# A change to a kernel

A Trainium2 kernel in Tile. Each change is traced through the code before it is run; then its result is given, and at the end why.

## The inputs

From the reference program:

~~~python
D_MODEL = 1024
BATCH = 1
SEQ = 512
DEPTH = 2
GRID_W = 64
CTX_LEN = 256
N_MIXERS = 2
N_ATTN_LAYERS = (DEPTH + N_MIXERS - 1) // N_MIXERS
N_RET_LAYERS = DEPTH // N_MIXERS
HEAD_DIM = 64
N_HEADS = D_MODEL // HEAD_DIM
N_KV_HEADS = N_HEADS // 4
GQA_GROUP = N_HEADS // N_KV_HEADS
WINDOW = 128
ATTN_BLOCK = 128
ATTN_PROJ = (N_HEADS + 2 * N_KV_HEADS) * HEAD_DIM
RET_HEADS = D_MODEL // 256
RET_QK_DIM = D_MODEL // RET_HEADS
RET_V_DIM = 2 * D_MODEL // RET_HEADS
RET_VWIDTH = 2 * D_MODEL
RET_CHUNK = 128
RET_PROJ = 2 * D_MODEL + 2 * RET_VWIDTH
D_FF = -(-8 * D_MODEL // (3 * 256)) * 256
ROPE_BASE = 10000.0
EPS = 1e-6
NEG_INF = -1e30
kernel_name = 'hybrid_swa_sink_retention_dit'
_drawn_inputs = setup_inputs
def setup_inputs(seed: int = 0) -> dict:
    key = jax.random.key(seed)
    ks = jax.random.split(key, 19)
    f32 = jnp.float32
    def nrm(k, shape, scale):
        return jax.random.normal(k, shape, f32) * scale
    gamma = 1.0 - 2.0 ** (-5.0 - np.arange(RET_HEADS))
    decay_init = jnp.asarray(np.log(gamma / (1.0 - gamma)), dtype=f32)
    return {
        'x': nrm(ks[0], (BATCH, SEQ, D_MODEL), 1.0),
        'c': nrm(ks[1], (BATCH, D_MODEL), 1.0),
        'ctx': nrm(ks[2], (BATCH, CTX_LEN, D_MODEL), 1.0),
        'c_ctx': nrm(ks[3], (D_MODEL,), 1.0),
        'ada_w': nrm(ks[4], (DEPTH, D_MODEL, 6 * D_MODEL), 0.5 * D_MODEL ** -0.5),
        'ada_b': nrm(ks[5], (DEPTH, 6 * D_MODEL), 0.02),
        'norm1_g': 1.0 + nrm(ks[6], (DEPTH, D_MODEL), 0.02),
        'norm2_g': 1.0 + nrm(ks[7], (DEPTH, D_MODEL), 0.02),
        'ffn_w_in': nrm(ks[8], (DEPTH, D_MODEL, 2 * D_FF), D_MODEL ** -0.5),
        'ffn_w_out': nrm(ks[9], (DEPTH, D_FF, D_MODEL), D_FF ** -0.5),
        'attn_w_qkv': nrm(ks[10], (N_ATTN_LAYERS, D_MODEL, ATTN_PROJ), D_MODEL ** -0.5),
        'attn_q_norm': 1.0 + nrm(ks[11], (N_ATTN_LAYERS, HEAD_DIM), 0.02),
        'attn_k_norm': 1.0 + nrm(ks[12], (N_ATTN_LAYERS, HEAD_DIM), 0.02),
        'attn_sink': nrm(ks[13], (N_ATTN_LAYERS, N_HEADS), 0.5),
        'attn_w_o': nrm(ks[14], (N_ATTN_LAYERS, N_HEADS * HEAD_DIM, D_MODEL), (N_HEADS * HEAD_DIM) ** -0.5),
        'ret_w_qkvg': nrm(ks[15], (N_RET_LAYERS, D_MODEL, RET_PROJ), D_MODEL ** -0.5),
        'ret_decay_logit': decay_init[None, None, :] + nrm(ks[16], (N_RET_LAYERS, 2, RET_HEADS), 0.01),
        'ret_gn_g': 1.0 + nrm(ks[17], (N_RET_LAYERS, RET_VWIDTH), 0.02),
        'ret_w_o': nrm(ks[18], (N_RET_LAYERS, RET_VWIDTH, D_MODEL), RET_VWIDTH ** -0.5),
    }
def setup_inputs(seed=0):
    import zlib
    import numpy as np
    out = dict(_drawn_inputs(seed))
    spreads = {}
    factors = {'norm1_g': 7.681,
     'norm2_g': 6.412,
     'attn_q_norm': 8.0,
     'attn_k_norm': 8.0,
     'attn_sink': 8.0,
     'ret_gn_g': 8.0}
    for name, (base, spread) in spreads.items():
        noise = np.random.default_rng([zlib.crc32(name.encode()), seed]).standard_normal(out[name].shape)
        drawn = base * np.exp(spread * noise) if base else spread * noise
        out[name] = jnp.asarray(drawn.astype(out[name].dtype))
    for name, factor in factors.items():
        out[name] = (out[name] * factor).astype(out[name].dtype)
    return out
~~~

## The kernel

This version passes the check below. Parts that the changes do not touch are left out, as marked.

~~~python
import math
from contextlib import ExitStack
import concourse.bass as bass
import concourse.tile as tile
from concourse import mybir
from concourse._compat import with_exitstack
F32 = mybir.dt.float32
F32R = mybir.dt.float32r
BF16 = mybir.dt.bfloat16
AF = mybir.ActivationFunctionType
ALU = mybir.AluOpType
P = 128
D = 1024
KT = D // P
# ... lines 15 to 42 left out
def dit_kernel(ctx, tc, xT, cT, crow, small, consts, masks, tabs0, tabs1, jtab, adaQ, adaN, adaT, wst, out):
    nc = tc.nc
    mult, add, sub = ALU.mult, ALU.add, ALU.subtract
# ... lines 46 to 50 left out
    rp = ctx.enter_context(tc.tile_pool(name="rp", bufs=1, reuse_waits="tile"))
    psJ = ctx.enter_context(tc.tile_pool(name="psJ", bufs=1, reuse_waits="tile", space=PSUM))
    def T(pool, cols, tag, bufs, dt=F32):
        return pool.tile([P, cols], dt, tag=tag, bufs=bufs, name=tag)
    def pj(n=512):
# ... lines 56 to 75 left out
    def after(ins, others):
        for o in others:
            tc.add_manual_dep(ins.ins, o.ins.name, order, reason="table set turn")
# ... lines 79 to 83 left out
        ins = nc.scalar.activation(*args, **kw)
# ... lines 85 to 88 left out
        ins = nc.scalar.activation(out_, in_, AF.Silu)
# ... lines 90 to 96 left out
    def w_raw(pool=None, bufs=2):
        raw = T(pool or rp, 1024, "wraw", bufs)
        nc.sync.dma_start(raw, wst[wpos[0]])
        wpos[0] += 1
        return raw
    def w_parts(pool, own=2):
        bufs = own
# ... lines 104 to 109 left out
    def next_w(pool, own=2, raw=None, behind=(), low=()):
        raw = raw or w_raw()
        hi, lo = w_parts(pool, own)
        after(nc.scalar.copy(hi, raw), behind)
        after(nc.vector.tensor_tensor(lo, raw, hi, op=sub), low)
        return hi, lo
    def mm3(o, w, x, first, last, behind=()):
        whi, wlo = w
        xhi, xlo = x
        after(nc.tensor.matmul(o, whi, xhi, start=first, stop=False), behind)
# ... lines 120 to 125 left out
        for k in range(KT):
            for w, o in zip(ws, os):
                ins = mm3(o, (w[0][:, k * P:(k + 1) * P], w[1][:, k * P:(k + 1) * P]), hs[k], k == 0, k == KT - 1)
            if k == at and between:
                between([ins])
    def split(t, hi, lo):
        nc.scalar.copy(hi, t)
        return nc.vector.tensor_tensor(lo, t, hi, op=sub)
    def load_stream(s, first=0, end=KT):
        res = []
        if s == 0:
            for k in range(KT):
                t = T(rp, 512, "res", 12)
                nc.sync.dma_start(t, xT[:, k, :])
                res.append(t)
        else:
            for k in range(first, end, 2):
                t = T(rp, 512, "res", 12)
                nc.sync.dma_start(t.rearrange("p (a n) -> p a n", a=2), cT[:, k:k + 2, :])
                res += [t[:, 0:SC], t[:, SC:2 * SC]]
        return res
    def t_sq(n):
        return T(rp, 512, "sq", 2)[:, :n]
    def t_hn(n):
        return T(rp, 512, "hn", 2)[:, :n]
    def t_y(s):
        return T(rp, NTOK[s], f"y{s}", 1)
    def neg_half_rstd(y, z, tot, count):
        first = lnexp(y, tot, AF.Ln, scale=1.0 / count, bias=eps)
        lnexp(y, y, AF.Exp, scale=-0.5)
        square = nc.scalar.activation(z, y, AF.Square, scale=0.5 / math.sqrt(count))
        nc.vector.scalar_tensor_tensor(z, tot, count * EPS, z, add, mult)
        nc.vector.scalar_tensor_tensor(y, z, -0.75, y, add, mult)
        return first, square
    ssq = [None, None]
    def add_square(s, k, t, c=slice(None), eng=nc.vector, tmp=t_sq, fresh=True):
        if k == 0:
            if fresh:
                ssq[s] = t_y(s)
            return nc.scalar.activation(ssq[s][:, c], t[:, c], AF.Square)
        sq = tmp(NTOK[s])[:, c]
        ins = nc.scalar.activation(sq, t[:, c], AF.Square)
        eng.tensor_tensor(ssq[s][:, c], ssq[s][:, c], sq, op=add)
        return ins
    def rms(s, c=slice(None), bank=pj, behind=()):
        y = ssq[s][:, c]
        n = y.shape[1]
        tot = bank()[:, :n]
        after(nc.tensor.matmul(tot, ones, y, start=True, stop=True), behind)
        return neg_half_rstd(y, t_sq(n), tot, D)
    hpool = [None]
    def t_h(s):
        return T(hpool[0], 512, ("h", "hc")[s], (16, 8)[s], F32R)
    def off_grid(pool, cols):
        nc.gpsimd.memset(T(pool, cols, "off%d" % cols, 1), 0.0)
    def h_tiles(s):
        hi = t_h(s)
        if s == 0:
            return hi, t_h(s)
        return hi[:, 0:SC], hi[:, SC:2 * SC]
    def modulate(l, s, which, k, res, h, c=slice(None), t=None, behind=()):
        y = ssq[s][:, c]
        if t is None:
            t = t_hn(y.shape[1])
        after(nc.vector.scalar_tensor_tensor(t, res[k][:, c], acol[l, s, which][:, k:k + 1], y, mult, mult), behind)
        hi, lo = h[0][:, c], h[1][:, c]
        b = mods[l, s][:, 3 * which, k:k + 1]
        nc.scalar.activation(hi, t, AF.Identity, bias=b)
        return nc.vector.scalar_tensor_tensor(lo, t, b, hi, add, sub)
    def norm_mod(l, s, which, res):
        h = []
        for k in range(KT):
            h.append(h_tiles(s))
            last = modulate(l, s, which, k, res, h[k])
        return h, last
    def gated_add(s, l, part, d, o, res):
        return nc.vector.scalar_tensor_tensor(res[d], o, mods[l, s][:, part, d:d + 1], res[d], mult, add)
    def cond_rows(pool):
        cr = T(pool, 2048, "crow", 1)
        nc.sync.dma_start(cr, crow.broadcast_to([P, 2048]))
        for i in range(2):
            silu(cr[:, i * 1024:(i + 1) * 1024], cr[:, i * 1024:(i + 1) * 1024])
        return cr
    tiled = []
    def ada_tile(l, part, d, streams, cr, behind, room, w=None):
        j = part * 8 + d
        if w is None:
            w = T(room, 1024, "adaw", 1 if l else 3)
        (nc.gpsimd if l else nc.sync).dma_start(w, adaT[l, j])
        for s in streams:
            junk = T(rp, 1024, "y0", 1, BF16) if l else T(room, 1024, "junk", 1, BF16)
            tiled.append(nc.vector.tensor_tensor_reduce(junk, w, cr[:, s * 1024:(s + 1) * 1024], 1.0,
                                                 sm_t[:, C_ADAB + l * 48 + j:C_ADAB + l * 48 + j + 1], mult, add,
                                                        mods[l, s][:, part, d:d + 1]))
            after(tiled[-1], behind)
    A = ExitStack()
    psA = A.enter_context(tc.tile_pool(name="psA", bufs=1, reuse_waits="tile", space=PSUM))
    hpool[0] = A.enter_context(tc.tile_pool(name="hA", bufs=1, reuse_waits="tile", side="right"))
    pT = lambda: T(psA, 512, "pT", 2)
    pO = lambda: T(psA, 512, "pO", 1)
    def cond_columns(pool):
        t = T(pool, 256, "ccol", 1).rearrange("p (k c) -> p k c", c=32)
        nc.vector.memset(t, 0.0)
        silu(t[:, :, 0:2], sm_t[:, C_C:C_C + 16].rearrange("p (k s) -> p k s", s=2))
        return t
    ccol = cond_columns(hpool[0])
    ln_exp_turn()
    def unit_load(u):
        w = []
        for kk in range(4):
            w.append(T(st_p, 1024, "adan", 8))
            nc.sync.dma_start(w[kk], adaN[u, kk])
        return [t[:, a * 512:(a + 1) * 512] for t in w for a in range(2)]
    def ada_unit(u, w, bank=pT, ccol=ccol):
        part, d0 = u // 2, u % 2 * 4
        o = bank()[:, 0:P]
        for k in range(KT):
            for j in range(4):
                nc.tensor.matmul(o[32 * j:32 * j + 32, :], ccol[:, k, :], w[k][:, j * P:(j + 1) * P],
                                 start=k == 0, stop=k == KT - 1)
        rows = t_sq(P)
        nc.scalar.copy(rows, o)
        def finish():
            t = bank()[:, 0:P]
            nc.tensor.transpose(t, rows, ident)
            tv = t.rearrange("p (j c) -> p c j", c=32)
            for s in range(2):
                nc.vector.tensor_tensor(mods[0, s][:, part, d0:d0 + 4], tv[:, s, :],
                                        sm_t[:, C_ADAB + 4 * u:C_ADAB + 4 * u + 4], op=add)
        return finish
    def ada_quarter_load(q):
        w = [T(st_p, 1024, "adan", 8) for _ in range(4)]
        for i in (2, 3, 0, 1):
            nc.sync.dma_start(w[i], adaQ[q, i // 2, i % 2])
        return w
    def quarter_product(o, w, part):
        for k2 in range(4):
            for j in range(4):
                k = 2 * k2 + j // 2
                c0 = (k % 4) * 256 + j % 2 * P
                nc.tensor.matmul(o[32 * j:32 * j + 32, part * P:(part + 1) * P], ccol[:, k, :],
                                 w[2 * part + k // 4][:, c0:c0 + P], start=k2 == 0, stop=k2 == 3)
    def quarter_columns(q, t, s, parts=(0, 1)):
        tv = t.rearrange("p (f h d c) -> p c h f d", f=2, h=2, d=2)
        bias = sm_t[:, C_ADAB:C_ADAB + 16].rearrange("p (f d) -> p f d", f=2)[:, :, 2 * q:2 * q + 2]
        f = slice(parts[0], parts[-1] + 1)
        col = mods[0, s][:, f, 2 * q:2 * q + 2]
        nc.vector.tensor_tensor(col, tv[:, s, 0, f], bias[:, f], op=add)
        nc.vector.tensor_tensor(col, tv[:, s, 1, f], col, op=add)
        if 1 in parts:
            fold_gain(0, s, 0, 2 * q, 2 * q + 2)
    def ada_quarter(q, w, copy, scale_fill, shift_fill, middle=None):
        o, t = pT()[:, 0:256], pT()[:, 0:256]
        scales, shifts = (T(st_p, P, "rows", 2) for _ in range(2))
        quarter_product(o, w, 1)
        copy(scales, o[:, P:])
        scale_fill()
        nc.tensor.transpose(t[:, P:], scales, ident)
        quarter_columns(q, t, 0, (1,))
        if middle:
            middle()
        quarter_product(o, w, 0)
        nc.scalar.copy(shifts, o[:, 0:P])
        shift_fill()
        nc.tensor.transpose(t[:, 0:P], shifts, ident)
        return lambda: quarter_columns(q, t, 0, (0,)), lambda: quarter_columns(q, t, 1)
    AK = ExitStack()
    akv = AK.enter_context(tc.tile_pool(name="akv", bufs=1, reuse_waits="tile"))
    psS = ExitStack()
# ... lines 295 to 297 left out
    h, raw = [[], []], []
# ... lines 299 to 302 left out
    def raw_cols(i, c):
        return raw[i][:, c] if i < 2 else raw[i][c.start // 512][:, c.start % 512:c.start % 512 + c.stop - c.start]
# ... lines 305 to 308 left out
    def low(i, c):
# ... lines 310 to 313 left out
    raw = [T(rp, 1024, "wraw", 2) for _ in range(2)]
    raw += [key_room(), key_room()]
# ... lines 316 to 384 left out
    def values(s, q, tiles=None):
# ... lines 386 to 399 left out
    def key_room_w(raw=None, behind=()):
        if raw is None:
            raw = w_raw()
            raw = raw[:, 0:512], raw[:, 512:1024]
        hi, lo = [], []
        for c in range(2):
            hi.append(T(akv, 512, "k", 8, F32R))
            lo.append(T(akv, 512, "k", 8, F32R))
            after(nc.scalar.copy(hi[c], raw[c]), behind)
            nc.vector.tensor_tensor(lo[c], raw[c], hi[c], op=sub)
# ... lines 410 to 439 left out
    with tc.manual_schedule(engines={mybir.EngineType.PE, mybir.EngineType.DVE, mybir.EngineType.Activation}):
# ... lines 441 to 452 left out
        hidden0(0, 0, 1, between=(lambda: low(0, quarters[0]), lambda: low(1, quarters[0])), shifts=c0)
# ... lines 454 to 456 left out
        low(2, HEAD)
# ... lines 458 to 462 left out
        hidden0(0, 2, 3, between=(lambda: low(0, quarters[1]), lambda: low(1, quarters[1])), shifts=c0, at=1)
        c1()
        high(2, BACK)
        low(2, BACK)
# ... lines 467 to 469 left out
        low(0, quarters[2])
        low(1, quarters[2])
# ... lines 472 to 481 left out
        low(3, HEAD)
        keys(0, 2)
        hidden0(1, 0, 1)
        low(0, quarters[3])
        low(1, quarters[3])
# ... lines 487 to 497 left out
        low(3, BACK)
# ... lines 499 to 511 left out
    with tc.manual_schedule(engines={mybir.EngineType.PE}):
# ... lines 513 to 520 left out
        ends.pop()()
# ... lines 522 to 525 left out
        ends.pop()()
# ... lines 527 to 541 left out
    def make_q(j, w=None, raw=None, behind=()):
        w = w or cut(next_w(None, 0, raw, behind, behind))
# ... lines 544 to 657 left out
        def turn(self, kis, heads, eng, behind=()):
# ... lines 659 to 711 left out
    for piece in make_q(1, raw=q_raw[1], behind=[key_last[1]]):
# ... lines 713 to 716 left out
    streams = []
    def load_streams():
        context = load_stream(1)
        streams.extend(((0, load_stream(0)), (1, context)))
# ... lines 721 to 739 left out
    def last_room_w():
        raw, lo = w_raw(), T(akv, 1024, "rope0", 1, F32R)
        hi = [T(akv, 512, "k", 8, F32R) for _ in range(2)]
        for c in range(2):
            cs = slice(512 * c, 512 * c + 512)
            after(nc.scalar.copy(hi[c], raw[:, cs]), copied[-1:])
            nc.vector.tensor_tensor(lo[:, cs], raw[:, cs], hi[c], op=sub)
        return [(hi[k // 4][:, k % 4 * P:k % 4 * P + P], lo[:, k * P:k * P + P]) for k in range(KT)]
    def out_part(s, d, k0, k1, bank=pj):
# ... lines 749 to 754 left out
        ins = gated_add(s, 0, 2, d, begun[s, d], streams[s][1])
        add_square(s, d, streams[s][1][d])
# ... lines 757 to 764 left out
    def unit_half():
        u, c, w = halves.pop()
# ... lines 767 to 782 left out
    end = lambda: ends.pop(0)()
# ... lines 784 to 803 left out
        behind = ()
# ... lines 805 to 822 left out
    PLAIN, ADA_FROM = 2, 4
# ... lines 824 to 830 left out
    (_, xr), (_, cres) = streams
# ... lines 832 to 853 left out
    F = ExitStack()
    psF = F.enter_context(tc.tile_pool(name="psF", bufs=1, reuse_waits="tile", space=PSUM))
    Q = ExitStack()
    hq = Q.enter_context(tc.tile_pool(name="hq", bufs=1, reuse_waits="tile", side="right"))
    fp = F.enter_context(tc.tile_pool(name="fp", bufs=1, reuse_waits="tile"))
# ... lines 859 to 862 left out
    tm = [fp32[k % 4][:, k // 4 * WIDE:(k // 4 + 1) * WIDE] for k in range(KT)]
    A = {(k, 0): parts(T(ep, 768, "aq", 8, F32R)) for k in range(KT)}
    A.update({(k, 1): parts(quarter()) for k in range(KT)})
    def latent_shape(w):
        h1 = THIRDS[0]
        for k in range(KT):
            t, b, (hi, lo) = tm[k], mods[0, 0][:, 3, k:k + 1], A[k, 0]
            nc.vector.scalar_tensor_tensor(t[:, 0:SX], xr[k], acol[0, 0, 1][:, k:k + 1], ssq[0], mult, mult)
            shaped.append((nc.scalar.activation(hi, t[:, h1], AF.Identity, bias=b),
                           nc.vector.scalar_tensor_tensor(lo, t[:, h1], b, hi, add, sub)))
            if k == 0:
                w.append(next_w(fp, 1))
    shaped, context_scaled = [], []
    def context_shape(behind):
        rms(1, behind=behind)
        for k in range(KT):
            for s, c in ((0, slice(384, SX)), (1, slice(SX, WIDE))):
                t = tm[k][:, c]
                if s:
                    context_scaled.append(nc.vector.scalar_tensor_tensor(t, cres[k], acol[0, 1, 1][:, k:k + 1], ssq[1],
                                                                         mult, mult))
                after(nc.scalar.activation(t, t, AF.Identity, bias=mods[0, s][:, 3, k:k + 1]), shaped[min(k + 2, KT - 1)][:1])
            split(tm[k][:, THIRDS[1]], *A[k, 1])
    park = T(fp, 2048, "crow", 1)
    def token_sums():
        h1, h2 = THIRDS
        for k in range(4):
            t1, t2 = tm[k], tm[k + 4]
            b1, b2 = (mods[0, 0][:, 3, i:i + 1] for i in (k, k + 4))
            stt = nc.vector.scalar_tensor_tensor
            nc.vector.tensor_tensor(t2[:, h2], t1[:, h2], t2[:, h2], op=add)
            stt(t1[:, h2], t1[:, h1], b1, t1[:, h2], add, sub)
            stt(t1[:, h1], t2[:, h2], b1, t1[:, h1], sub, sub)
            stt(park[:, k * 384:(k + 1) * 384], t2[:, h1], b2, t1[:, h1], add, sub)
            for n, t in ((1, t2[:, h2]), (3, t1[:, h2]), (2, t1[:, h1])):
                hi, lo = S[n, k] = parts(quarter())
                ins = nc.scalar.copy(hi, t)
                if n == 3:
                    thirds.append(ins)
                nc.vector.tensor_tensor(lo, t, hi, op=sub)
    def last_sum():
        for k in range(4):
            S[4, k] = parts(quarter())
            split(park[:, k * 384:(k + 1) * 384], *S[4, k])
    S, thirds = {}, []
    operand = {"11": lambda k: A[k, 0], "12": lambda k: A[k + 4, 0], "22": lambda k: A[k + 4, 1],
               **{n: (lambda k, n=n: S[n, k]) for n in (1, 2, 3, 4)}}
    def new_act():
        return T(ep, 2 * WIDE, "act", 5, F32R)
    def finish_half(a, i, t, up):
        nc.vector.tensor_tensor(t, t, up, op=mult)
        c = THIRDS[i]
        rounded[0] = nc.scalar.copy(a[:, c], t)
        return nc.vector.tensor_tensor(a[:, c.start + WIDE:c.stop + WIDE], t, a[:, c], op=sub)
    def project_half(w, i, tag):
        o = bank(tag)
        project(w, [A[k, i] for k in range(KT)], o)
        return o
    def gate_half(w, i):
        t = t_hn(384)
        silu(t, project_half(w, i, "X"))
        return t
    def plain(w, ts=()):
        a = new_act()
        ts = [*ts, *(gate_half(w[0], i) for i in range(len(ts), 2))]
        for i in range(2):
            finish_half(a, i, ts[i], project_half(w[1], i, "Y"))
        return a
    def first_two(w, w1):
        a, ts = new_act(), []
        for i in range(2):
            X, Y = bank("X"), bank("Y")
            project_pair(w, [A[k, i] for k in range(KT)], (X, Y), None if i else context_shape)
            t = t_sq(384)
            silu(t, X)
            finish_half(a, i, t, Y)
            if i == 0:
                ts.append(gate_half(w1[0], 0))
                w1.append(spare_w(context_scaled[3:4], context_scaled[3:4]))
        return a, plain(w1, ts)
# ... lines 943 to 951 stand in the diff
        l_, r_ = slice(0, 512), slice(512, 1024)
        b11 = w_parts(fp, 1)
        after(nc.scalar.copy(b11[0], g), copied_up if f == PLAIN + 1 else [])
        nc.vector.tensor_tensor(b11[1], g, b11[0], op=sub)
        t1 = T(fp, 512, "bhi", 1, F32R), T(fp, 512, "blo", 1, F32R)
        nc.vector.tensor_tensor(g[:, l_], u[:, l_], g[:, l_], op=sub)
        split(g[:, l_], *t1)
        nc.vector.tensor_tensor(g[:, l_], u[:, r_], g[:, l_], op=sub)
        nc.vector.tensor_tensor(g[:, r_], g[:, r_], g[:, l_], op=sub)
        b24 = w_parts(fp, 1)
        high = nc.scalar.copy(b24[0], g)
        half = nc.vector.tensor_tensor(b24[1], g, b24[0], op=sub)
        if middle:
            for ins in thirds:
                after(ins, [high])
            middle()
        nc.vector.tensor_tensor(u[:, l_], u[:, r_], u[:, l_], op=sub)
        b3 = w_parts(fp, 1)
        third = nc.scalar.copy(b3[0], u)
        nc.vector.tensor_tensor(b3[1], u, b3[0], op=sub)
        if cr:
            ada_next(half)
        X, Y, Z = bank("X"), bank("Y"), bank("Z")
        c11, c12, c22, c21 = t_hn(384), t_hn(384), t_sq(384), t_sq(384)
        a = new_act()
        product(Y, operand["11"], b11, 0, True)
        ins = [nc.scalar.copy(c11, Y)]
        after(rounded[0], ins)
        after(third, ins)
        product(X, operand["12"], b11, 512, True)
        nc.vector.tensor_tensor(c11, c11, X, op=add)
        silu(c11, c11)
        product(Y, operand[2], b24, 0, False)
        copies[:] = [nc.scalar.copy(c12, Y)]
        product(Z, operand[1], t1, 0, True)
        copies.append(nc.scalar.copy(c21, Z))
        product(Y, operand[3], b3, 0, False)
        copied_up[:] = [nc.scalar.copy(c22, Y)]
        nc.vector.tensor_tensor(c22, c22, c21, op=add)
        product(Z, operand[4], b3, 512, False)
        nc.vector.tensor_tensor(c12, c12, Z, op=add)
        finish_half(a, 0, c12, c11)
        last_product[0] = product(Y, operand["22"], b24, 512, False)
# ... lines 995 to 1004 stand in the diff
        for c in range(2):
            hi, lo = (T(ep, 768, "aq", 8, F32R)[:, 0:512] for _ in range(2))
            src = raw[:, 512 * c:512 * c + 512]
            after(nc.scalar.copy(hi, src), copies[:1])
            nc.vector.tensor_tensor(lo, src, hi, op=sub)
            w[0].append(hi)
            w[1].append(lo)
        copies.pop(0)
        return w
    def out_products(o, wd, c0, acts, c, step, behind=(), ks=None):
        gsz = len(acts)
        for k in ks or range(gsz):
            a, b = divmod(c0 + k * step, 512)
            ws = [x[a][:, b:b + P] if isinstance(x, list) else x[:, c0 + k * step:c0 + k * step + P] for x in wd]
            mm3(o, ws, (acts[k][:, c], acts[k][:, c.start + WIDE:c.stop + WIDE]), k == 0, k == gsz - 1,
                () if k else behind)
    def output(acts):
        nd = 1024 // (len(acts) * P)
        w = []
        for d in range(KT):
            if len(w) * nd <= d:
                w.append(next_w(fp, 1, raw_turn()))
            for s, res, c in streams:
                o = bank("Z")[:, 0:SC] if s else pj()
# ... lines 1029 to 1035 stand in the diff
            added.append(nc.vector.scalar_tensor_tensor(res[d][:, part], o, mods[0, s][:, 5, d:d + 1],
                                                        res[d][:, part], mult, add))
            add_square(s, d, res[d], part, eng=nc.gpsimd if s else nc.vector, fresh=fresh)
        for s, res, c, part in ((0, xr, HALVES[0], HALVES[0]), (1, cres, slice(SX, WIDE), slice(0, SC)),
                                (0, xr, HALVES[1], HALVES[1])):
# ... lines 1041 to 1047 stand in the diff
                else:
                    begun.append(o)
                    out_products(o, w[0], d * P, acts, c, 2 * P, last_product, range(3))
                    if not d:
                        continue
# ... lines 1053 to 1059 stand in the diff
                    ln_exp_turn()
                    rms(0, HALVES[0], lambda: bank("X"))
                elif d == 2 and c.start and not s:
                    rms(1, bank=lambda: bank("Y"))
    def unit(u):
        w = [T(hq, 768, "aq", 20)[:, 0:512] for _ in range(KT - 4 * (u == 11))]
        if u == 11:
            more = T(fp, 2048, "crow", 1)
            w += [more[:, i * 512:(i + 1) * 512] for i in range(4)]
# ... lines 1069 to 1078 stand in the diff
    w01 = [next_w(fp, 1)]
    latent_shape(w01)
    first = first_two(w01, [next_w(fp, 1, low=shaped[-1])])
    columns = cond_columns(hq)
    ends = [unit(10), unit(11)]
    token_sums()
    f, prev = 0, None
    for gsz in FFN_GROUPS:
        acts = []
        for i in range(gsz):
            if f < PLAIN:
                acts.append(first[f])
                if f == 1:
                    ends.pop(0)()
            else:
                a, end = seven(last_sum if f == PLAIN else None)
                acts.append(a)
                if f == PLAIN:
                    ends.pop(0)()
                    cr = cond_rows(fp)
                if i or f == PLAIN + 2:
                    ada_next(end)
            if i == 0 and prev is not None:
# ... lines 1102 to 1108 stand in the diff
    wsel[0] = 2
    last_output(prev)
    F.close()
    E.close()
    for l, s, w in ((1, 0, 0), (1, 1, 0), (1, 0, 1)):
        fold_gain(l, s, w)
    wsel[0] = 0
    R = ExitStack()
    hS = H.enter_context(tc.tile_pool(name="hS", bufs=1, reuse_waits="tile", side="right"))
    psR = R.enter_context(tc.tile_pool(name="psR", bufs=1, reuse_waits="tile", space=PSUM))
    qw = R.enter_context(tc.tile_pool(name="qw", bufs=1, reuse_waits="tile"))
    qa = R.enter_context(tc.tile_pool(name="qa", bufs=1, reuse_waits="tile"))
    qp = R.enter_context(tc.tile_pool(name="qp", bufs=1, reuse_waits="tile"))
    W4 = lambda n: T(psR, 512, n, 2)
    h_sum = [(T(hS, 512, "sA", 16, F32R), T(hS, 512, "sA", 16, F32R)) for _ in range(KT)]
    h_first = [T(hpool[0], 512, "aq", 12, F32R) for _ in range(4)]
    h_rest = [(T(hpool[0], 512, "aq", 12, F32R), T(hpool[0], 512, "aq", 12, F32R)) for _ in range(4)]
    chunk_base = wpos[0]
    def chunk(i, own=False):
        raw = T(qw, 1024, "wx", 4) if own else T(rp, 1024, "wraw", 2)
        nc.sync.dma_start(raw, wst[i])
        return raw
    def split_chunk(raw, behind=(), low=()):
        hi, lo = w_parts(qp)
        after(nc.scalar.copy(hi, raw), behind)
        last_split[0] = nc.vector.tensor_tensor(lo, raw, hi, op=sub)
        after(last_split[0], low)
        return hi, lo
    last_split, hm = [None], []
    def t_qk(dt=F32R):
        return T(hpool[0], 512, "qk", 8, dt)
    def operands(first, sums):
        def of(n):
            if isinstance(n, int):
                return lambda k: [a[:, HALVES[n % 2 if n < 3 else n == 3]] for a in sums[2 * k + (n in (2, 3))]]
            return lambda k: first(4 * (n[1] == "2") + k, int(n[0]) - 1)
        return of
    def token_sums(hm, part, sh2, sums, behind=()):
        q1, q2 = HALVES
        shift = mods[1, 0][:, part]
        nc.vector.tensor_tensor(sh2[:, 0:4], shift[:, 0:4], shift[:, 4:8], op=add)
        for k in range(4):
            t1, t2 = hm[k], hm[k + 4]
            after(nc.vector.scalar_tensor_tensor(t2[:, q2], t1[:, q2], sh2[:, k:k + 1], t2[:, q2], add, add), behind)
            nc.vector.tensor_tensor(t1[:, q2], t1[:, q1], t1[:, q2], op=sub)
            nc.vector.scalar_tensor_tensor(t1[:, q1], t2[:, q2], shift[:, k:k + 1], t1[:, q1], sub, sub)
            nc.vector.scalar_tensor_tensor(t2[:, q1], t2[:, q1], shift[:, k + 4:k + 5], t1[:, q1], add, sub)
            for i, t in enumerate((t2, t1)):
                last = split(t, *sums[2 * k + i])
        return last
    def first_quarters(k, half):
        if k < 4:
            return h_first[k][:, 0:SC], h_first[k][:, SC:2 * SC]
        return [a[:, HALVES[half]] for a in h_rest[k - 4]]
    quarter_of = operands(first_quarters, h_sum)
    def latent_norm(ks, half, behind=()):
        b, y, c = mods[1, 0], ssq[0], HALVES[half]
        for k in ks:
            if not half:
                hm.append(t_qk(F32))
            t = hm[k][:, c]
            after(nc.vector.scalar_tensor_tensor(t, xr[k][:, c], acol[1, 0, 0][:, k:k + 1], y[:, c], mult, mult), behind)
            if k < 4 and half:
                continue
            hi, lo = first_quarters(k, half)
            nc.scalar.activation(hi, t, AF.Identity, bias=b[:, 0, k:k + 1])
            nc.vector.scalar_tensor_tensor(lo, t, b[:, 0, k:k + 1], hi, add, sub)
    h_ctx = []
    def context_norm():
        h, last = norm_mod(1, 1, 0, cres)
        h_ctx.extend(h)
        return last
    def context_half(i):
        return lambda k: h_ctx[4 * i + k]
    def product_q(o, a, w, first):
        for k in range(4):
            xhi, xlo = a(k)
            for e in range(2):
                ws = slice(k * 256 + e * P, k * 256 + e * P + P)
                for i, (p, r) in enumerate(((w[0], xhi), (w[1], xhi), (w[0], xlo))):
# ... lines 1189 to 1191 left out
    def product_v(os, a, w, first, tiles=(0, 1)):
# ... lines 1193 to 1213 left out
    def strips(hd, behind=(), pieces=None):
# ... lines 1215 to 1242 left out
        ins = product_v(Y, quarter_of("11"), w, True, (0,))
# ... lines 1244 to 1256 left out
    b11, Yv, vt, ins = values_first(b11)
    rms(0, HALVES[1], bank=pj, behind=[ins])
    for hd in range(RH):
# ... lines 1260 to 1347 left out
        for ins in [] if hd else late:
# ... lines 1349 to 1458 left out
        def turned(c):
            for e, (hi, lo) in enumerate(yt):
# ... lines 1461 to 1463 left out
                low = nc.vector.scalar_tensor_tensor(lo[:, c], t, gn, hi[:, c], mult, sub)
            return high, low
# ... lines 1466 to 1506 left out
        def first_weights(room, behind=(), low=()):
            raw = w_raw()
            hi, lo = room()
            ahead.append((hi, lo))
            after(nc.scalar.copy(hi, raw), behind)
            after(nc.vector.tensor_tensor(lo, raw, hi, op=sub), low)
# ... lines 1513 to 1519 left out
        def second_norm(k, c, behind=()):
# ... lines 1521 to 1542 left out
        scaled.append(rms(0, HALVES[0], behind=behind)[1])
# ... lines 1544 to 1546 left out
    F = ExitStack()
    psF = F.enter_context(tc.tile_pool(name="psF", bufs=1, reuse_waits="tile", space=PSUM))
    fa = F.enter_context(tc.tile_pool(name="fa", bufs=1, reuse_waits="tile"))
    fp = F.enter_context(tc.tile_pool(name="fp", bufs=1, reuse_waits="tile"))
    ring += [rp, rp, hW, hW, fp, fp]
    wsel[0] = 4
    sh2 = T(fp, 16, "sh2", 1)
    sA = [(T(fp, 512, "sA", 16, F32R), T(fp, 512, "sA", 16, F32R)) for _ in range(KT)]
    off_grid(fp, 48)
# ... lines 1556 to 1563 left out
        muls.append(nc.vector.tensor_tensor(t, t, uo, op=mult))
# ... lines 1565 to 1580 left out
    def seven(added, behind=()):
        g, u = w_raw(fp, 2), w_raw()
        b11 = w_parts(fp, 4)
        b22 = T(hM, 512, "hm", 8, F32R), T(hM, 512, "hm", 8, F32R)
        b14, b32 = w_parts(fp, 4), w_parts(fp, 4)
        after(nc.scalar.copy(b11[0], g), behind)
        after(nc.vector.tensor_tensor(b11[1], g, b11[0], op=sub), behind)
        split(u[:, 512:1024], *b22)
        sums = quarter_sums(g, u)
        if added:
            after(sums[0], muls[-1:])
            after(sums[1], added[:1])
        for (hi, lo), t, i in ((b14, g, 1), (b32, u, 2)):
            after(nc.scalar.copy(hi, t), finished[-1:] if added else [])
            after(nc.vector.tensor_tensor(lo, t, hi, op=sub), added[i:i + 1])
        X, Y, Z = (T(psF, 512, n, 2)[:, 0:SC] for n in "XYZ")
# ... lines 1597 to 1619 left out
    def output(acts, final):
# ... lines 1621 to 1623 left out
        for d in range(KT):
            while len(w) * nd <= d:
                w.append(next_w(fp, 4))
# ... lines 1627 to 1631 left out
            added.append(gated_add(0, 1, 5, d, o, xr))
# ... lines 1633 to 1635 left out
    f, prev, added = 0, None, []
    for gsz in FFN_GROUPS:
        acts = []
        for i in range(gsz):
            if f < 2:
                acts.append(first[f])
            elif f == 2:
                w = [next_w(fp, behind=scaled), next_w(fp, behind=done[-1:], low=done[-1:])]
                token_sums(hm, 3, sh2, sA, done[7:8])
                acts.append(plain(w))
            else:
                acts.append(seven(added if f == 3 else [], finished[-1:] + added[2:3] if f == 4 else []))
# ... lines 1648 to 1708 left out
def _tables(np):
# ... lines 1710 to 1721 left out
    cr, sr, cc, sc = _angles(np, 64)
    cos = np.concatenate([cr, cr, cc, cc], 1).T
    sin = np.concatenate([-sr, sr, -sc, sc], 1).T
    tabs0 = np.stack([np.concatenate([cos, cos]), np.concatenate([sin, sin])], 1)
    cr, sr, cc, sc = _angles(np, 256)
    tabs1 = np.stack([np.concatenate([cr, cc], 1).T, np.concatenate([sr, sc], 1).T], 1)
# ... lines 1728 to 1776 left out
~~~

## The check

Each version is built for the chip and then run in the instruction-level simulator with its race detector on. The run must end, and the outputs must be finite and agree with the reference within bounds. A version can fail by a data race, a semaphore race, a deadlock, NaN or inf, wrong values, a read of memory that it has not written, or a refusal by the build. The simulator fills memory that was never written with NaN and refuses most reads of bytes that still belong to an earlier tile. Tile gives a tile its slot at its first write; tiles of one tag take their slots in the order in which the code first writes them, while other ready work may be reordered; a deadlock over slots is found when the kernel is built. The race detector takes semaphore waits and drains, with what follows from them, as order. Queue order serves between TensorE's matmuls and transposes, except in the row-tile case below; on another engine it does not order a compute instruction's write after an earlier compute instruction's read, whatever the distance. It also counts as data races, when nothing orders them, two engines on one PSUM bank and 32-partition quadrant, reads included; two matmuls from different row tiles of one tiling mode into one bank and quadrant; and two Pool instructions in which different Q7 cores both read or both write the same 16 partitions, the cores being counted from each operand's start partition. A wait on an engine's compute instruction covers its earlier compute instructions. Most reads of SBUF or PSUM bytes last written under another tensor's name are refused, padding included.

## Change 1, to the kernel above

~~~diff
--- before.py
+++ after.py
@@ -943,9 +943,10 @@
     def raw_turn():
         raws[0] += 1
         return w_raw(None if raws[0] % 3 else fp, 2 if raws[0] % 3 else 1)
-    def ada_next(behind):
-        if ada_q and f >= ADA_FROM:
-            ada_tile(*ada_q.pop(0), cr, [behind], fp)
+    def ada_next(behind, both=False):
+        q = both_q if both else ada_q
+        if q and f >= ADA_FROM:
+            ada_tile(*q.pop(0), cr, [behind], fp)
     last_product, copies, rounded, copied_up = [None], [], [None], []
     def seven(middle=None):
         g, u = raw_turn(), raw_turn()
@@ -995,10 +996,12 @@
         silu(c21, Y)
         return a, finish_half(a, 1, c22, c21)
     streams = ((0, xr, slice(0, SX)), (1, cres, slice(SX, WIDE)))
+    spared = []
     def spare_w(behind=(), low=()):
         raw, w = w_raw(), (T(fp, 1024, "wraw", 1, F32R), T(fp, 1024, "adaw", 1, F32R))
         after(nc.scalar.copy(w[0], raw), behind)
-        after(nc.vector.tensor_tensor(w[1], raw, w[0], op=sub), low)
+        spared[:] = [nc.vector.tensor_tensor(w[1], raw, w[0], op=sub)]
+        after(spared[0], low)
         return w
     def token_room_w():
         raw, w = raw_turn(), ([], [])
@@ -1029,7 +1032,7 @@
                 out_products(o, w[d // nd], d % nd * P, acts, c, nd * P)
                 ins = gated_add(s, 0, 5, d, o, res)
                 if cr and s == 0 and d % 2:
-                    ada_next(ins)
+                    ada_next(ins, True)
     def last_output(acts):
         w, added, begun = [], [], []
         def sum_up(s, d, o, res, part, fresh):
@@ -1041,7 +1044,9 @@
             for d in range(KT):
                 if len(w) * 2 <= d:
                     w.append((token_room_w, token_room_w, lambda: next_w(fp, 1, raw_turn()),
-                              lambda: spare_w(added[1:2]))[len(w)]())
+                              lambda: spare_w(added[0:1]))[len(w)]())
+                    if len(w) == 4:
+                        after(added[3], spared)
                 o = bank("Z")[:, 0:SC] if d % 2 else pj(SC)
                 if s or c.start or d > 1:
                     out_products(o, w[d // 2], d % 2 * P, acts, c, 2 * P, last_product)
@@ -1053,7 +1058,7 @@
                     for i, p in enumerate(begun):
                         out_products(p, w[0], i * P, acts, c, 2 * P, ks=(3,))
                     sum_up(s, 0, begun[0], res, part, True)
-                    for ins in tiled[-2:]:
+                    for ins in tiled[-1:]:
                         after(ins, added)
                 sum_up(s, d, o, res, part, s == 1 or c.start == 0)
                 if s and d == 2:
@@ -1069,10 +1074,10 @@
         for k in range(KT):
             nc.sync.dma_start(w[k], adaN[u, k // 2][:, k % 2 * 512:k % 2 * 512 + 512])
         return ada_unit(u, w, pj, columns)
-    ada_q = []
+    ada_q, both_q = [], []
     for i in range(2 * KT):
         ada_q += [(1, 2 + (2 * i + e) // KT, (2 * i + e) % KT, (0,)) for e in range(2)]
-        ada_q.append((1, i // KT, i % KT, (0, 1)))
+        both_q.append((1, i // KT, i % KT, (0, 1)))
     wsel[0] = 0
     raws = [0]
     cr = None
@@ -1102,7 +1107,7 @@
                 output(prev)
             f += 1
         prev = acts
-    assert not ada_q
+    assert not ada_q and not both_q
     Q.close()
     H = ExitStack()
     hpool[0] = H.enter_context(tc.tile_pool(name="hR", bufs=1, reuse_waits="tile", side="right"))
~~~

### Trace

1. The diff, hunk by hunk.
   - `ada_next(behind, both=False)` picks one of two lists.
   - `spare_w` keeps its DVE subtraction in `spared`. Tags: "wraw" (fp), "adaw" (fp).
   - `output` passes `True`, so its calls draw on `both_q`.
   - `last_output` calls `spare_w(added[0:1])` instead of `added[1:2]`, then `after(added[3], spared)`.
   - `tiled[-2:]` becomes `tiled[-1:]`. Tags: "adaw", "y0".
   - The work list is divided into `ada_q` and `both_q`, and the assert covers both.

2. Contents of the lists. `for i in range(2 * KT)` makes 16 trips.
   - Trip 0 adds (1,2,0,(0,)) and (1,2,1,(0,)) to `ada_q`, and (1,0,0,(0,1)) to `both_q`. Trip 8 adds parts 4,4 and part 1. Trip 15 adds (1,5,6), (1,5,7) and (1,1,7).
   - `ada_q` has 32 entries over parts 2 to 5, stream 0. `both_q` has 16 over parts 0 and 1, both streams.
   - The set of 48 tiles, their bias index j and their `mods` columns are as before; only the order differs. The `fold_gain` calls for layer 1 come after the loop, so each column they read has its writer traced earlier.

3. Does each list run empty before the assert?
   - D_FF is 2816, which is 22 tiles of 128. `seven` runs for f = 2 to 21. `if cr: ada_next(half)` counts only when f >= 4, which gives 18 calls.
   - `if i or f == PLAIN + 2` gives a call at each f from 4 to 21, save those that start a group after f = 4.
   - FFN_GROUPS is left out. `last_output` uses `range(3)` and `ks=(3,)`, so the last group has four. The term `f == PLAIN + 2` is needed only if a group starts at 4.
   - With groups of at most four, such as 4,4,4,4,2,4, the starts after 4 are 8, 12, 16 and 18. That gives 14 calls, and 18 + 14 = 32, exactly `ada_q`.
   - `output` makes four calls, at odd d of stream 0. It runs at f = 4, 8, 12, 16, 18: 20 calls for 16 entries, and the guard `if q` absorbs the rest. With 2,4,4,4,4,4 the counts would be 32 and 16.
   - The exact 32 rests on a left-out constant, but both natural groupings empty both lists.

4. Names. `spared` is bound before `first_two` calls `spare_w`. `both_q` is bound before the main loop, the first caller of `ada_next` that reaches it. `spared[:] = [...]` changes the closed-over list in place, so no local shadows it. All are defined in time.

5. Slots of "adaw" and "y0" under the new order. Both have one slot.
   - A two-stream tile writes junk twice, as an earlier two-stream tile did. Each tile's DMA into "adaw" must wait for the previous tile's DVE readers.
   - Could a tile be held behind an instruction that needs a later tile? The `behind` values are `half`, `end` or a gated add of that moment, in code order. None of them reads `mods[1, s]`, "adaw" or "y0", so the chain runs forward only.

6. `tiled[-1:]`. After step 3 the last call is `ada_next(end)` at f = 21, a single-stream tile, so `tiled[-1]` is its only product.
   - The hold is placed at d == 1, after `sum_up(s, 0, ...)`; `added` then has one entry, the DVE add for d = 0.
   - Does added[0] need `tiled[-1]`? It reads a PSUM bank, `mods[0, 0]` part 5 and `res[0]`. The products need `w[0]` and the last act. None is written by that tile.
   - The Square that first writes the new "y0" tile waits for the junk to be released, hence for `tiled[-1]`, hence for added[0]; added[0] precedes that Square in its own data flow as well. No cycle. Freeing `tiled[-2]` from the hold only removes an edge.

7. When is `added[3]` indexed? At d = 0 the loop continues without a sum. At d = 1 both sums 0 and 1 are made, then one per trip for d = 2 to 5. `len(w)` becomes 4 at d = 6, when `added` holds six entries, so index 3 exists. The inner test lies within `if len(w) * 2 <= d`, so it fires once, and `spared` then holds this call's subtraction.

8. Does `after(added[3], spared)` close a cycle? The subtraction needs a raw tile, w[0] and the "adaw" slot.
   - "adaw" is released by `tiled[-1]`, which waits for added[0]. That is before added[3].
   - `raw_turn` counts: 20 sevens use 40. Four outputs of four acts use 4 each and one of two acts uses 2: 18. So `last_output` gets turns 59, 60 and 61. Turn 60 is divisible by 3 and goes to fp; 59 and 61 go to rp.
   - The spare raw takes the slot of 59 in rp (two slots), released by the first `token_room_w`. The spare's high part takes the fp "wraw" slot of 60, released by the second.
   - Those splits write "aq" slots once held by `A[k, 0]`: 4 + 4 tiles for 8 slots, last read by products of the last `seven`. They are behind `copies`, also from that `seven`.
   - The high copy is behind added[0]. Nothing in the chain waits for added[3], for w[2] of d = 4 and 5, or for a bank that added[3] releases.

9. The edge points from a DVE instruction traced earlier to one traced later. Is that usable? The tile hold at d == 1 makes the same kind of forward edge, and the scheduler orders on leaving the context. The edge settles only DVE order: added[0], `tiled[-1]`, the subtraction, added[3]. The ScalarE queue sees the high copy, whose needs lie before added[3], so a copy placed ahead of the squares for d = 3 waits on nothing behind it.

10. Data order. The manual edges stand in for no semaphore: reads of `w[1]` by the matmuls for d = 6 and 7, the reuse of "adaw" and the junk in "y0" are tile accesses whose waits Tile generates. No operand changes engine, memory, dtype or shape. No new PSUM bank user appears.

11. Weighing. The riskiest new access is the early write of the spare's low part into "adaw" ahead of added[3]. It closes because `tiled[-1]` waits, of all the adds, for added[0] alone and turns 59 and 60 are freed by the token-room splits. The remaining doubt is the unprinted grouping behind the exact count of 32. The forecast is that the version builds, runs to its end and agrees with the reference.

Verdict before the run: it passes the check (chance of passing: 83 in 100).

### Result

The version passed the check.

## Why change 1 passed

A near version deadlocked:

~~~text
DeadlockException: Deadlock detected!
Tile adaw_9208 (needed by I-9210, InstTensorTensor from kernel.py::1004) is waiting for a slot of tag 'adaw' (without tag= or offset=, a tile's tag is its name) of pool 'fp' (bufs=1); all of that tag's slots are held by adaw_9070.
Tile sq_9162 (needed by I-9163, InstActivation from kernel.py::167) is waiting for a slot of tag 'sq' (without tag= or offset=, a tile's tag is its name) of pool 'rp' (bufs=2); all of that tag's slots are held by sq_9118, sq_9145.
[cut]
~~~

From that version to this one:

~~~diff
--- before.py
+++ after.py
@@ -207,8 +207,7 @@
             silu(cr[:, i * 1024:(i + 1) * 1024], cr[:, i * 1024:(i + 1) * 1024])
         return cr
-    tiled, tile_streams = [], []
+    tiled = []
     def ada_tile(l, part, d, streams, cr, behind, room, w=None):
         j = part * 8 + d
-        tile_streams.append(streams)
         if w is None:
             w = T(room, 1024, "adaw", 1 if l else 3)
@@ -1046,8 +1045,7 @@
                 if len(w) * 2 <= d:
                     w.append((token_room_w, token_room_w, lambda: next_w(fp, 1, raw_turn()),
-                              lambda: spare_w(added[1:2]))[len(w)]())
+                              lambda: spare_w(added[0:1]))[len(w)]())
                     if len(w) == 4:
-                        for ins in last_tile:
-                            after(ins, spared)
+                        after(added[3], spared)
                 o = bank("Z")[:, 0:SC] if d % 2 else pj(SC)
                 if s or c.start or d > 1:
@@ -1061,4 +1059,6 @@
                         out_products(p, w[0], i * P, acts, c, 2 * P, ks=(3,))
                     sum_up(s, 0, begun[0], res, part, True)
+                    for ins in tiled[-1:]:
+                        after(ins, added)
                 sum_up(s, d, o, res, part, s == 1 or c.start == 0)
                 if s and d == 2:
@@ -1075,5 +1075,5 @@
             nc.sync.dma_start(w[k], adaN[u, k // 2][:, k % 2 * 512:k % 2 * 512 + 512])
         return ada_unit(u, w, pj, columns)
-    ada_q, both_q, last_tile = [], [], []
+    ada_q, both_q = [], []
     for i in range(2 * KT):
         ada_q += [(1, 2 + (2 * i + e) // KT, (2 * i + e) % KT, (0,)) for e in range(2)]
@@ -1108,5 +1108,4 @@
             f += 1
         prev = acts
-    last_tile += tiled[-len(tile_streams[-1]):]
     assert not ada_q and not both_q
     Q.close()
~~~

The fragile place is the one slot of "adaw" in `fp`. `spare_w` gives its low part that slot through `T(fp, 1024, "adaw", 1, F32R)`, so its subtraction cannot be placed until the last ada tile's product has read the tile already there.

The near version ordered them the other way. `last_tile += tiled[-len(tile_streams[-1]):]` names that product, and `for ins in last_tile: after(ins, spared)` puts it behind the subtraction. The message shows this wait: adaw_9208, needed by I-9210, an InstTensorTensor, waits for a slot held by adaw_9070. The product is not named; likely it is the reader of adaw_9070. The waiting sq_9162 is likely downstream of the same block.

The passing version drops that edge, which removes the cycle, and orders the product with `for ins in tiled[-1:]: after(ins, added)` instead. At d == 1 `added` holds one entry, the add for d = 0, which needs no "adaw" tile. `after(added[3], spared)` then delays a later add, and `spare_w(added[0:1])` asks only for the first. The order added[0], tile product, subtraction, added[3] has no way back.

The message and the code's `bufs` of 1 show the wait on a held slot; that a tile keeps its slot until its readers are done is how Tile releases tiles. The build found the deadlock, so no program reached a chip.

The trace in hindsight. Step 8 decided it: the subtraction needs the "adaw" slot, released by `tiled[-1]`, which of all the adds waits for added[0] alone; step 6 showed that added[0] does not need that tile. Recounted: 18 + 14 = 32 calls on `ada_q`; 20 sevens and 18 output loads make 58 turns, so 59, 60 and 61 fall in `last_output`; six entries of `added` stand at d = 6. Steps 3, 6 and 8 rest on FFN_GROUPS, which is left out, with both guessed groupings giving 32 calls on `ada_q` and 58 turns, and 20 or 16 calls for the 16 entries of `both_q`. The pass settles the emptiness of both lists and the usability of the forward edge doubted in step 9.

To carry over. When a manual dependency is moved among users of a one-slot tag, check that no reader of the tile holding the slot is ordered after the first writer of the tile that takes the slot next.
